# A change to a kernel

A Trainium2 kernel in raw Bass. Each change is traced through the code before it is run; then its result is given, and at the end why.

## The inputs

From the reference program:

~~~python
D_MODEL = 1024
BATCH = 1
SEQ = 1024
DEPTH = 1
DEC_BATCH = 1
DEC_SEQ = 64
PAST_LEN = 2048
CHUNK = 64
N_META = 16
EPS = 1e-6
D_POOL = D_MODEL // 2
POOL_WINDOWS = (2, 4, 8, 16)
N_POOL_GROUPS = len(POOL_WINDOWS)
POOL_GROUP_DIM = D_POOL // N_POOL_GROUPS
POOL_PAD = max(POOL_WINDOWS) - 1
GLA_HEADS = 4
GLA_DK = D_MODEL // 16
GLA_DV = D_MODEL // 8
D_QK = GLA_HEADS * GLA_DK
D_V = GLA_HEADS * GLA_DV
GATE_RANK = 16
GATE_TAU = 16.0
D_MIX = D_POOL + D_V
IN_SPLITS = (D_POOL, D_POOL + D_QK, D_POOL + 2 * D_QK, D_POOL + 2 * D_QK + D_V, D_POOL + 2 * D_QK + 2 * D_V)
D_IN = D_POOL + 2 * D_QK + 2 * D_V + GATE_RANK
N_GROUPS = 4
EXPERTS_PER_GROUP = 8
N_EXPERTS = N_GROUPS * EXPERTS_PER_GROUP
D_EXPERT = D_MODEL // 2
MOE_BLOCK = 128
kernel_name = 'hybrid_pool_gla_hiermoe_stream_step'
_drawn_inputs = setup_inputs
def setup_inputs(seed: int = 0) -> dict:
    key = jax.random.key(seed)
    ks = jax.random.split(key, 24)
    n = lambda i, shape: jax.random.normal(ks[i], shape, jnp.float32)
    return {
        'x_prompt': n(0, (BATCH, SEQ, D_MODEL)),
        'x_sample': n(1, (DEC_BATCH, DEC_SEQ, D_MODEL)),
        'state_pool': n(2, (DEPTH, DEC_BATCH, POOL_PAD, D_POOL)),
        'state_gla': n(3, (DEPTH, DEC_BATCH, GLA_HEADS, GLA_DK, GLA_DV)),
        'meta_tokens': n(4, (N_META, D_MODEL)),
        'norm_mix': 1.0 + 0.02 * n(5, (DEPTH, D_MODEL)),
        'w_in': n(6, (DEPTH, D_MODEL, D_IN)) * D_MODEL ** -0.5,
        'w_gate_up': n(7, (DEPTH, GATE_RANK, D_QK)) * GATE_RANK ** -0.5,
        'b_gate': 0.1 * n(8, (DEPTH, D_QK)),
        'w_pool': n(9, (DEPTH, N_POOL_GROUPS, POOL_GROUP_DIM, POOL_GROUP_DIM)) * POOL_GROUP_DIM ** -0.5,
        'pool_scale': 1.0 + 0.02 * n(10, (DEPTH, D_POOL)),
        'gla_norm': 1.0 + 0.02 * n(11, (DEPTH, D_V)),
        'w_out': n(12, (DEPTH, D_MIX, D_MODEL)) * D_MIX ** -0.5,
        'norm_ffn': 1.0 + 0.02 * n(13, (DEPTH, D_MODEL)),
        'w_router_group': n(14, (DEPTH, D_MODEL, N_GROUPS)) * D_MODEL ** -0.5,
        'b_router_group': 0.01 * n(15, (DEPTH, N_GROUPS)),
        'w_router_expert': n(16, (DEPTH, D_MODEL, N_EXPERTS)) * D_MODEL ** -0.5,
        'b_router_expert': 0.01 * n(17, (DEPTH, N_EXPERTS)),
        'w_expert_gate': n(18, (DEPTH, N_EXPERTS, D_MODEL, D_EXPERT)) * D_MODEL ** -0.5,
        'w_expert_up': n(19, (DEPTH, N_EXPERTS, D_MODEL, D_EXPERT)) * D_MODEL ** -0.5,
        'w_expert_down': n(20, (DEPTH, N_EXPERTS, D_EXPERT, D_MODEL)) * D_EXPERT ** -0.5,
        'norm_final': 1.0 + 0.02 * n(21, (D_MODEL,)),
    }
def setup_inputs(seed=0):
    import zlib
    import numpy as np
    out = dict(_drawn_inputs(seed))
    spreads = {}
    factors = {'gla_norm': 8.667,
     'b_router_group': 64.0,
     'b_router_expert': 5.051,
     'norm_final': 7.523,
     'pool_scale': 5.149,
     'norm_ffn': 2.994}
    for name, (base, spread) in spreads.items():
        noise = np.random.default_rng([zlib.crc32(name.encode()), seed]).standard_normal(out[name].shape)
        drawn = base * np.exp(spread * noise) if base else spread * noise
        out[name] = __import__('jax').numpy.asarray(drawn.astype(out[name].dtype))
    for name, factor in factors.items():
        out[name] = (out[name] * factor).astype(out[name].dtype)
    return out
~~~

## The kernel

This version passes the check below. Parts that the changes do not touch are left out, as marked.

~~~python
from contextlib import ExitStack
import concourse.bass as bass
from concourse import mybir
import numpy as np
F32 = mybir.dt.float32
BF16 = mybir.dt.bfloat16
I32 = mybir.dt.int32
ALU = mybir.AluOpType
ACT = mybir.ActivationFunctionType
AX = mybir.AxisListType
P = 128
D = 1024
KD = D // P
SEQ = 1024
SAMPLE = 64
CHUNK = 64
META = 16
PADS = CHUNK - META
TILES = (SAMPLE + PADS + META + SEQ) // P
# ... lines 20 to 36 left out
NE = GROUPS * PER_GROUP
# ... lines 38 to 40 left out
BLOCK = 96
TOKENS = SAMPLE + META + SEQ
PICKS = 2
EXTRA_PER_E = (TOKENS - 1) // BLOCK
EXTRA = (PICKS * TOKENS - 1) // BLOCK
PICK_ROWS = PICKS * TILES * P
EARLY_ROWS = PICK_ROWS - PICKS * P
OUT_ROWS = [SAMPLE] + [P] * (TILES - 1)
NO_ROW = 4096
# ... lines 50 to 56 stand in the diff
REST = D // 4
REST_AT = [(6, 0), (7, 0), (6, REST)]
# ... lines 59 to 65 stand in the diff
    COL[_n] = (_at, _at + _w)
    _at += _w
N_CONST = _at
def constants():
# ... lines 70 to 72 left out
    def put(name, v):
        c[:, COL[name][0]:COL[name][1]] = v
# ... lines 75 to 78 left out
    put("count_fix", np.concatenate([w / np.minimum(np.arange(META) + 1, w) for w in WINDOWS])[None, :])
    put("iota_block", (SPREAD * (np.arange(BLOCK) % RUN) + np.arange(BLOCK) // RUN)[None, :])
    put("iota_e", np.arange(NE)[None, :])
    put("first_g", GROUPS - np.arange(GROUPS)[None, :])
# ... lines 83 to 88 stand in the diff
    return c
def wait_parted(eng, sem, value, parted):
    eng.wait_ge(sem, value)
    if not isinstance(value, int):
        eng.sem_inc(parted, 1)
class Steps:
    def __init__(self, eng, sem):
        self.eng, self.sem, self.per, self.n, self.base = eng, sem, None, 0, 0
# ... lines 97 to 99 left out
    def __call__(self, ins):
        ins.then_inc(self.sem, 1)
        self.n += 1
    def settle(self):
        self.eng.wait_ge(self.sem, self.base + self.n)
    def then(self, ins):
        self(ins)
        self.settle()
    def end(self):
        assert self.per in (None, self.n)
        self.per = self.n
def build(nc, x_all, state_pool, state_gla, norm_mix, w_in, w_gate_up, b_gate, w_pool, pool_scale, gla_norm, w_out,
# ... lines 112 to 117 stand in the diff
            return ctx.enter_context(nc.sbuf_tensor(name, shape, dt))
        def sem(name):
            return ctx.enter_context(nc.semaphore(name))
# ... lines 121 to 132 left out
        cst = sb("cst", [P, N_CONST])
        def con(name, rows=P):
            return cst[0:rows, COL[name][0]:COL[name][1]]
        ident = con("ident")
# ... lines 137 to 139 left out
        before_bf = sb("before_bf", [P, P], BF16)
        causal_i = sb("causal_i", [P, P], I32)
        g_mix = sb("g_mix", [P, KD])
# ... lines 143 to 150 left out
        ss_own = sb("ss_own", [P, 3])
        b_r_sb = sb("b_r_sb", [P, NL])
        h_all = sb("h_all", [P, TILES, D])
# ... lines 154 to 184 left out
        hs = sb("hs", [P, KD, P])
        hss = sb("hss", [P, 1])
        hnT = sb("hnT", [P, KD, P])
# ... lines 188 to 200 left out
        prod = sb("prod", [P, PICKS, NE])
        prod_e = sb("prod_e", [P, PICKS, NE])
        at_rank = sb("at_rank", [P, PICKS, BLOCK])
        counts = sb("counts", [P, NE])
        token = sb("token", [P, PICKS])
        rk = sb("rk", [P, PICKS])
        rank_all = sb("rank_all", [P, TILES, PICKS])
        e_all = sb("e_all", [P, TILES, PICKS])
        gate_all = sb("gate_all", [P, TILES, PICKS])
        idx_f = sb("idx_f", [BLOCK, NE])
        idx_i = sb("idx_i", [BLOCK, NE], I32)
# ... lines 212 to 226 left out
        rows = [spare[0:BLOCK, 0:D], xs[0:BLOCK, :, :].rearrange("p k n -> p (k n)")]
        rowsT = [xnT[:, :, 0:BLOCK], hnT[:, :, 0:BLOCK]]
        first_bank = (bank[0], bank[5])
        first_sel = gate_work[:, 0, 0, 0:BLOCK]
        sig = mixT[:, 0:3, :].rearrange("p k n -> p (k n)")
        gs = mixT[:, 3:6, :].rearrange("p k n -> p (k n)")
        hid = [osq[:, 0:3, :].rearrange("p k n -> p (k n)"), silu_r[:, 0:3, :].rearrange("p k n -> p (k n)")]
# ... lines 234 to 241 stand in the diff
        x_lo = sb("x_lo", [P, EXTRA])
        x_hi = sb("x_hi", [P, EXTRA])
        x_at = sb("x_at", [P, 4])
        def lot(n):
            return arena[:, n * D:(n + 1) * D]
        y1 = [lot(2 * i) for i in range(TILES)]
# ... lines 248 to 254 stand in the diff
            setup_dve setup_pool w_up_zero z_ready qk_ready ge_ready eb_ready enb_ready edec_ready u_ready er_ready v_ready kz_ready
            osq_ready rs_ready xs_ready hs_ready rexp_ready
            xnT_ready ga_ready cum_ready dec_ready qi_ready ki_ready kdec_ready sums_ready pooled_ready silu_ready
# ... lines 258 to 264 stand in the diff
        g_in = [sem(f"g_in{b}") for b in range(2)]
        u_in = [sem(f"u_in{b}") for b in range(2)]
        d_in = [sem(f"d_in{b}") for b in range(2)]
# ... lines 268 to 274 stand in the diff
        GATE_SMALL, STATE_SMALL, LATE_SMALL = 1 + ZQ, 4, 7
# ... lines 276 to 279 left out
        @block.sync
# ... lines 281 to 287 stand in the diff
            ]
# ... lines 289 to 303 left out
            assert (len(gate_small), len(state_small), len(late_small)) == (GATE_SMALL, STATE_SMALL, LATE_SMALL)
# ... lines 305 to 313 stand in the diff
                load_w_in("w_u_in", U0, Q0)
                for out, src in state_small:
                    sp.dma_start(out, src).then_inc(s["state_small_in"], 16)
                load_w_in("w_r_in", R0, D_IN - ZC)
                sp.dma_start(h_all[:, 1, :], x_tiles[:, 1, :]).then_inc(s["x1_in"], 16)
                load_w_in("w_v_in", V0, R0)
                for out, src in late_small:
# ... lines 321 to 357 stand in the diff
            with sp.If(n_x > 0):
                with sp.Fori(0, EXTRA) as n:
                    with sp.If(n < n_x):
                        e = sp.value_load(steer[0:1, bass.ds(n + 1, 1)], min_val=0, max_val=NE - 1)
                        sp.dma_start(wg[0], w_eg[bass.ds(e * D, D), :].rearrange("(p k) n -> p k n", k=KD)).then_inc(s["x_w"], 16)
                        sp.dma_start(wu[0], w_eu[bass.ds(e * D, D), :].rearrange("(p k) n -> p k n", k=KD)).then_inc(s["x_w"], 16)
                        sp.dma_start(wd[0], w_ed[bass.ds(e * FF, FF), :].rearrange("(k p) n -> p k n", p=P)).then_inc(s["x_w"], 16)
                        wait_parted(sp, s["x_stored"], 16 * n + 16, s["parted"])
# ... lines 366 to 368 left out
            for i in range(TILES):
                for k, y in ((0, y1[i]), (1, y2[i])):
# ... lines 371 to 377 stand in the diff
                    sp.dma_start(y_prompt[(i - 1) * P:i * P, :], y2[i]).then_inc(s["outs_stored"], 16)
            sp.wait_ge(s["outs_stored"], 16 * (2 * PAIRS + 2 + TILES))
        @block.gpsimd
        def _(pool):
# ... lines 382 to 385 left out
            def windows(i, first=False):
                pool.wait_ge(s["u_ready"], i + 1)
                w = HIST + P
                g = s["pool_steps"]
                nc.gpsimd.tensor_tensor(sum2[:, :, 1:w], u_ext[:, :, 1:w], u_ext[:, :, 0:w - 1], ALU.add).then_inc(g, 1)
                pool.wait_ge(g, 3 * i + 1)
                nc.gpsimd.tensor_tensor(sum4[:, 1:, 3:w], sum2[:, 1:, 3:w], sum2[:, 1:, 1:w - 2], ALU.add).then_inc(g, 1)
                pool.wait_ge(g, 3 * i + 2)
# ... lines 394 to 417 stand in the diff
                    wait_parted(pool, ye_stored[b], 16 * t, s["parted"])
                nc.gpsimd.tensor_copy(pick_idx[b][:, :], idx_i[:, bass.ds(e, 1)]).then_inc(s["pick_idx_ready"], 1)
                wait_parted(pool, s["pick_idx_ready"], e + 1, s["parted"])
                wait_parted(pool, s["ye_ready"], YE_STEPS * (e + 1), s["parted"])
                nc.gpsimd.indirect_dma_start(y_dram, bass.IndirectOffsetOnAxis(ap=pick_idx[b][:, :], axis=0), ye[b], None,
                                             bounds_check=PICK_ROWS - 1, oob_is_err=False).then_inc(ye_stored[b], 16)
            pool.wait_ge(s["u_kept"], 2)
            pool.wait_ge(s["pooled_ready"], TILES)
            pool.memset(rows[0], 0.0).then_inc(s["first_rows_zero"], 1)
# ... lines 427 to 449 stand in the diff
            pool.wait_ge(s["pe_eT"], NE)
# ... lines 451 to 462 stand in the diff
        def _(act):
            A = nc.scalar.activation
            front = Steps(act, s["act_front"])
            back = Steps(act, s["act_back"])
            once = Steps(act, s["act_once"])
            final = Steps(act, s["act_fin"])
            def rstd(steps, x, squares, out):
# ... lines 470 to 472 left out
                wait_parted(act, steps.sem, steps.base + steps.n, s["parted"])
            def x_scale(steps, i, first=False):
                x = h_all[:, bass.ds(i, 1), :]
                if not first:
                    wait_parted(act, s["pe_xT"], 2 * i, s["parted"])
# ... lines 478 to 519 left out
            def front_end(i, first=False):
# ... lines 521 to 523 left out
                A(v_sb[:, :], bank[6][:, :], ACT.Copy).then_inc(s["v_ready"], 1)
                act.wait_ge(s["pe_kT"], i + 1)
                A(kz[:, :], bank[2][:, 0:PAIRS * P], ACT.Copy).then_inc(s["kz_ready"], 1)
# ... lines 527 to 529 left out
                for r in range(2):
                    A(osq[:, r::2, :], o_of(r), ACT.Square).then_inc(s["osq_ready"], 1)
            def back_h(j, first=False):
                act.wait_ge(s["h_added"], j + 1)
# ... lines 534 to 539 stand in the diff
                act.wait_ge(s["hs_ready"], j + 1)
                for k in range(PICKS):
                    act.dma_start(hn_dram[bass.ds(j * (PICKS * P) + k * P, P), :], hs[:, :, :].rearrange("p k n -> p (k n)")).then_inc(s["hn_stored"], 16)
            def back_o(j, steps=back):
# ... lines 544 to 546 left out
                A(flat, flat, ACT.Exp, scale=-0.5).then_inc(s["rs_ready"], 1)
            def back_router(j):
                act.wait_ge(s["logits_ready"], j + 1)
                A(eG[:, :], dG[:, :], ACT.Exp, accum_out=rt[:, 8:9]).then_inc(s["rexp_ready"], 1)
                A(rt[:, 9:10], rt[:, 7:8], ACT.Exp).then_inc(s["rexp_ready"], 1)
            def body(i, first=False, last=False, second=False):
                front.begin(i)
                front_z(i, first)
                if not first:
                    back.begin(i - 1)
                    back_o(i - 1)
                if second:
                    scale_w_out(2, KD - 1)
                if not (first or second):
                    back_router(i - 2)
                front_gates(i, first)
                if second:
                    scale_w_out(KD - 1, KD)
                front_u(i, first)
                if first:
                    act.wait_ge(s["x1_in"], 16)
                if second:
                    act.wait_ge(s["x_rest_in"], 16)
                if not last:
                    x_scale(front, i + 1)
                front_r(i, first)
                front_pool(i, first, mixT_last if last else mixT)
                if last:
                    front_end(i)
                    back_o(i, once)
                if not first:
                    back_h(i - 1, second)
                    back.end()
                if not last:
                    front_end(i, first)
                    front.end()
# ... lines 583 to 589 left out
            act.wait_ge(s["setup_dve"], 4)
# ... lines 591 to 593 left out
            act.wait_ge(s["late_small_in"], 16 * LATE_SMALL)
# ... lines 595 to 601 left out
            once.then(A(ss_own[:, 0:1], ss_own[:, 0:1], ACT.Identity, bias=eps[:, 0:1]))
            back_router(j - 1)
# ... lines 604 to 617 stand in the diff
                act.wait_ge(s["pe_g"], e + 1)
                if not (first and b == 0):
                    act.wait_ge(s["hid_ready"], 2 * e)
                A(sig[:, 0:NH], bank[2 + b][:, 0:NH], ACT.Exp, scale=-1.0).then_inc(s["sig_ready"], 1)
                act.wait_ge(s["pe_d"], e + 1)
                if not first:
                    act.wait_ge(ye_stored[b], 16 * t)
                for half in range(2):
                    A(ye[b][:, half * OWN:(half + 1) * OWN], bank[6 + half][0:BLOCK, 0:OWN], ACT.Copy).then_inc(s["ye_ready"], 1)
                for g, (n, c) in enumerate(REST_AT):
                    A(ye[b][g * TG:(g + 1) * TG, 2 * OWN:D], bank[n][BLOCK:P, c:c + REST], ACT.Copy).then_inc(s["ye_ready"], 1)
            act.wait_ge(s["hn_stored"], 16 * PICKS * TILES)
# ... lines 630 to 649 left out
            for i in range(TILES):
# ... lines 651 to 654 left out
                A(fss[0:r, i:i + 1], fss[0:r, i:i + 1], ACT.Exp, scale=-0.5).then_inc(s["frstd_ready"], 1)
        @block.vector
        def _(dve):
# ... lines 658 to 660 left out
            rank = Steps(dve, s["dve_rank"])
            once = Steps(dve, s["dve_once"])
            V.memset(one_dv[:, :], 1.0 / DV).then_inc(s["setup_dve"], 1)
            V.memset(ones_bf[:, :], 1.0).then_inc(s["setup_dve"], 1)
            V.memset(counts[:, :], 0.0).then_inc(s["setup_dve"], 1)
            V.memset(eps[:, :], EPS).then_inc(s["setup_dve"], 1)
# ... lines 667 to 676 stand in the diff
                    dve.wait_ge(s["pe_v"], i)
                for half in range(2):
                    dve.wait_ge(s["pe_xT"], 2 * i + half + 1)
                    k = slice(half * KD // 2, (half + 1) * KD // 2)
                    V.tensor_tensor(xnT[:, k, :], bank[half][:, :].rearrange("p (k n) -> p k n", n=P),
                                    g_mix[:, k].unsqueeze(2).to_broadcast([P, KD // 2, P]), ALU.mult).then_inc(s["xnT_ready"], 1)
# ... lines 683 to 708 left out
            def front_pool(i, first=False):
# ... lines 710 to 717 left out
                for g in range(NG):
                    src = sum2 if g in (0, 2) else sum4
# ... lines 720 to 829 left out
            def back_weights(j):
                dve.wait_ge(s["rexp_ready"], 2 * j + 2)
                rank.then(V.tensor_scalar(rt[:, 4:5], rt[:, 9:10], 1.0, rt[:, 8:9], ALU.add, ALU.mult))
                rank.then(V.reciprocal(rt[:, 5:6], rt[:, 4:5]))
# ... lines 834 to 839 stand in the diff
                rank(V.tensor_tensor(counts[:, :], bank[7][:, 128:128 + NE], counts[:, :], ALU.add))
                Mk = M[:, :, :, :].rearrange("p k g e -> p k (g e)")
                rank(V.tensor_tensor(prod[:, :, :], Mk, R[:, :].unsqueeze(1).to_broadcast([P, PICKS, NE]), ALU.mult))
# ... lines 843 to 854 stand in the diff
                rank(V.tensor_tensor(M_tok[:, :, :], Mk, token[:, :].unsqueeze(2).to_broadcast([P, PICKS, NE]), ALU.mult))
                first_of_tile = rt[:, 10:11]
                rank.then(V.tensor_tensor(first_of_tile, Mk[:, 0, 0:1], Mk[:, 1, 0:1], ALU.add))
                dve.wait_ge(s["pe_rank"], j + 1)
                rank.then(V.tensor_tensor(R[:, :], bank[7][:, 64:64 + NE], counts[:, :], ALU.add))
                V.tensor_scalar(first_sel, con("iota_block"), R[:, 0:1], first_of_tile, ALU.is_equal, ALU.mult).then_inc(s["first_sel_ready"], 1)
                rank(V.tensor_tensor(counts[:, :], bank[7][:, 128:128 + NE], counts[:, :], ALU.add))
                rank.then(V.tensor_tensor(prod[:, :, :], Mk, R[:, :].unsqueeze(1).to_broadcast([P, PICKS, NE]), ALU.mult))
                rank.then(V.tensor_reduce(rk[:, :], prod[:, :, :], AX.X, ALU.add))
                rank(V.tensor_scalar(at_rank[:, 0, :], con("iota_block"), rk[:, 0:1], None, ALU.is_equal))
                V.tensor_scalar(at_rank[:, 1, :], con("iota_block"), rk[:, 1:2], None, ALU.is_equal).then_inc(s["onehot_ready"], 1)
# ... lines 866 to 871 stand in the diff
                V.tensor_tensor(idx_f[:, :], idx_f[:, :], bank[7][0:BLOCK, 192:192 + NE], ALU.add).then_inc(s["idx_added"], 1)
            def body(i, first=False, last=False, second=False, third=False):
                ranking = not (first or second)
                front.begin(i)
                if not first:
                    back.begin(i - 1)
                    back_o(i - 1)
                front_gates(i, first)
                if ranking:
                    rank.begin(i - 2)
                    back_rank(i - 2, third)
                front_decays(i, first)
                if ranking:
                    back_idx(i - 2)
                    back_weights(i - 2)
                if first:
                    dve.wait_ge(s["pe_hist_T"], 1)
                    V.tensor_copy(u_ext[:, :, 0:HIST], bank[7][:, 0:NG * HIST].rearrange("p (g n) -> p g n", g=NG)).then_inc(s["history_in"], 1)
                    dve.wait_ge(s["state_small_in"], 16 * STATE_SMALL)
                    dve.wait_ge(s["history_in"], 1)
                front_pool(i, first)
                front_silu(i)
                if not (first or last):
                    back_h(i - 1)
                    back_turned(i - 1, second)
                if not last:
                    x_turned(i + 1)
                front_gla(i, first)
# ... lines 900 to 906 stand in the diff
            dve.wait_ge(s["late_small_in"], 16 * LATE_SMALL)
            body(1, second=True)
# ... lines 909 to 933 left out
            V.tensor_copy(first_idx[:, :], idx_f[:, 0:1]).then_inc(s["first_idx_ready"], 1)
# ... lines 935 to 940 left out
            def rows_turned(e, b, halves=range(2)):
                for half in halves:
                    if isinstance(e, int) and e == 0 and half == 0:
# ... lines 944 to 949 stand in the diff
                                    g_ffn[:, k].unsqueeze(2).to_broadcast([P, KD // 2, BLOCK]), ALU.mult).then_inc(s["eT_ready"], 1)
# ... lines 951 to 953 left out
            V.tensor_tensor(idx_i[:, :], idx_f[:, :], bank[7][0:BLOCK, 192:192 + NE], ALU.add).then_inc(s["idx_ready"], 1)
# ... lines 955 to 958 left out
            def expert(t, b, last=False):
                e = 2 * t + b
                moe.begin(e)
                dve.wait_ge(s["sig_ready"], e + 1)
# ... lines 963 to 968 left out
                    V.tensor_tensor(hid[b][:, part], bank[4 + half][:, 0:NH // 2], gs[:, part], ALU.mult).then_inc(s["hid_ready"], 1)
# ... lines 970 to 993 left out
                st(V.tensor_tensor(own_x[:, :, :], con("iota_x").unsqueeze(2).to_broadcast([P, EXTRA, NE]),
                                   upto[:, :].unsqueeze(1).to_broadcast([P, EXTRA, NE]), ALU.is_ge))
# ... lines 996 to 1008 left out
            once.then(V.tensor_copy(token[:, :], con("pick")))
# ... lines 1010 to 1014 left out
                st(V.tensor_scalar(x_lo[:, :], con("edge_x"), x_at[:, 0:1], None, ALU.is_le))
                st(V.tensor_scalar(x_hi[:, :], con("edge_x"), float(BLOCK), x_at[:, 0:1], ALU.add, ALU.is_gt))
                st(V.tensor_tensor(x_lo[:, :], x_lo[:, :], x_hi[:, :], ALU.mult))
                st(V.tensor_tensor(x_hi[:, :], x_lo[:, :], con("edge_x"), ALU.mult))
# ... lines 1019 to 1062 left out
                                       op0=ALU.mult, op1=ALU.add).then_inc(s["fin_ready"], 1)
            def normalize(i):
# ... lines 1065 to 1071 stand in the diff
                if i:
                    normalize(i - 1)
            normalize(TILES - 1)
        @block.tensor
        def _(pe):
            mm = nc.tensor.matmul
# ... lines 1078 to 1246 left out
            def body(i, first=False, second=False, last=False):
                ranking = not (first or second)
                proj_z(i, first)
                proj_qk_gate(i, first)
                if ranking:
                    ranks(i - 2)
                proj_u(i, first)
                if first:
                    pe.wait_ge(s["state_small_in"], 16 * STATE_SMALL)
                    turn_history()
                if ranking:
                    mark(i - 2)
                proj_r(i, first)
                if not (first or last):
                    project_out(i - 1)
                    pool_mix(i)
                proj_v(i, 0, 6, first)
                if first or last:
                    pool_mix(i)
                if not (first or last):
                    turn_h(i - 1)
                proj_v(i, 6, KD)
                if not last:
                    if not first:
                        pe.wait_ge(s["hnT_ready"], 2 * i)
                    turn_x(i + 1)
                turn_k(i)
                scores(i)
                chunk_products(i)
                if last:
                    pe.wait_ge(s["mixo_ready"], i)
                    for k in range(KD):
                        out_step(0, k, bank[0], mixT)
                elif not first:
                    router(i - 1)
# ... lines 1282 to 1291 stand in the diff
                body(i)
            body(TILES - 1, last=True)
# ... lines 1294 to 1313 left out
            done.then_inc(s["pe_half_out"], 1)
# ... lines 1315 to 1317 left out
            router_own(1).then_inc(s["pe_router"], 1)
# ... lines 1319 to 1321 left out
                    last = turn(bank[4 + 2 * n][0:HIST, g * P:(g + 1) * P], u_keep[:, n, g, :], P)
# ... lines 1323 to 1329 stand in the diff
                    mm(first_bank[half][:, k * BLOCK:(k + 1) * BLOCK], rows[0][:, c:c + P], ident[0:BLOCK, 0:BLOCK], start=k == 0, stop=False,
                       skip_group_check=True)
# ... lines 1332 to 1334 left out
            pe.wait_ge(s["hs_ready"], TILES)
# ... lines 1336 to 1342 stand in the diff
            last.then_inc(s["pe_eT"], 1)
# ... lines 1344 to 1347 left out
            def turn_rows(e, b, count):
                pe.wait_ge(rows_in[b], count)
                for half in range(2):
                    for k in range(4):
                        c = (4 * half + k) * P
                        last = turn(bank[half][:, k * BLOCK:(k + 1) * BLOCK], rows[b][:, c:c + P], BLOCK)
                last.then_inc(s["pe_eT"], 1)
# ... lines 1355 to 1382 left out
            def expert(t, b, last=False):
                e = 2 * t + b
                first = isinstance(e, int) and e == 0
                pe.wait_ge(s["eT_ready"], 1 if first else 2 * e + 2)
                pe.wait_ge(g_in[b], 16 * t + 16)
                up(bank[2 + b], wg[b], b, first=first).then_inc(s["pe_g"], 1)
                pe.wait_ge(u_in[b], 16 * t + 16)
                if first:
                    pe.wait_ge(s["pool_out_ready"], 2)
# ... lines 1392 to 1398 stand in the diff
                    pe.wait_ge(s["ye_ready"], YE_STEPS * e)
                down(b).then_inc(s["pe_d"], 1)
# ... lines 1401 to 1409 left out
            pe.wait_ge(s["ye_ready"], YE_STEPS * NE)
# ... lines 1411 to 1430 left out
def kernel(**inputs):
# ... lines 1432 to 1435 left out
    pads = np.zeros((PADS, D), np.float32)
# ... lines 1437 to 1470 left out
~~~

## The check

Each version is built for the chip and then run in the instruction-level simulator with its race detector on. The run must end, and the outputs must be finite and agree with the reference within bounds. A version can fail by a data race, a semaphore race, a deadlock, NaN or inf, wrong values, a read of memory that it has not written, or a refusal by the build. The simulator fills memory that was never written with NaN and refuses most reads of bytes that still belong to an earlier tile. The race detector takes semaphore waits and drains, with what follows from them, as order. Queue order serves between TensorE's matmuls and transposes, except in the row-tile case below; on another engine it does not order a compute instruction's write after an earlier compute instruction's read, whatever the distance. It also counts as data races, when nothing orders them, two engines on one PSUM bank and 32-partition quadrant, reads included; two matmuls from different row tiles of one tiling mode into one bank and quadrant; and two Pool instructions in which different Q7 cores both read or both write the same 16 partitions, the cores being counted from each operand's start partition. A wait on an engine's compute instruction covers its earlier compute instructions. Most reads of SBUF or PSUM bytes last written under another tensor's name are refused, padding included.

## Change 1, to the kernel above

~~~diff
--- before.py
+++ after.py
@@ -50,7 +50,7 @@
 SPREAD = 16
 RUN = BLOCK // SPREAD
 BIG = 3.0e38
-START_BUSY, ROWS_BUSY = 36, 44
+START_BUSY, ROWS_BUSY = 54, 44
 TG = 32
 TGS = BLOCK // TG
 OWN = 3 * D // 8
@@ -59,7 +59,7 @@
 assert TGS * TG == BLOCK == P - TG and 2 * OWN + REST == D
 _WIDTHS = [("ident", P), ("keep", PAIRS * P), ("causal", P), ("before", P), ("count_fix", NG * META),
            ("iota_block", BLOCK), ("iota_e", NE), ("first_g", GROUPS), ("first_e", PER_GROUP), ("pick", PICKS),
-           ("valid", 1), ("block_edge", EXTRA_PER_E), ("iota_x", EXTRA), ("edge_x", EXTRA)]
+           ("valid", 1), ("pad_row", 1), ("rank_edge", RUN - 1), ("block_edge", EXTRA_PER_E), ("iota_x", EXTRA), ("edge_x", EXTRA)]
 COL = {}
 _at = 0
 for _n, _w in _WIDTHS:
@@ -83,6 +83,8 @@
     put("first_e", PER_GROUP - np.arange(PER_GROUP)[None, :])
     put("pick", p + P * np.arange(PICKS)[None, :] - NO_ROW)
     put("valid", (p < SAMPLE) | (p >= SAMPLE + PADS))
+    put("pad_row", NO_ROW * (1 - ((p < SAMPLE) | (p >= SAMPLE + PADS))))
+    put("rank_edge", SPREAD * (1 + np.arange(RUN - 1))[None, :])
     put("block_edge", BLOCK * (1 + np.arange(EXTRA_PER_E))[None, :])
     put("iota_x", np.arange(EXTRA)[None, :])
     put("edge_x", BLOCK * np.arange(EXTRA)[None, :])
@@ -112,6 +114,7 @@
           norm_ffn, w_router, b_router, w_eg, w_eu, w_ed, norm_final, const,
           y_prompt, y_sample, pool_prompt, gla_prompt, pool_sample, gla_sample):
     hn_dram = nc.dram_tensor("hn_rows", (PICK_ROWS, D), F32, kind="Internal").ap()
+    block_dram = nc.dram_tensor("block_rows", (NE * BLOCK, D), F32, kind="Internal").ap()
     y_dram = nc.dram_tensor("pick_rows", (PICK_ROWS, D), F32, kind="Internal").ap()
     with ExitStack() as ctx:
         def sb(name, shape, dt=F32):
@@ -234,8 +237,13 @@
         ye = [v_spare[0:BLOCK, :], hs[0:BLOCK, :, :].rearrange("p k n -> p (k n)")]
         NH = KF * BLOCK
         assert NH <= 3 * P
+        rk_over = sb("rk_over", [P, PICKS])
+        slot_of = sb("slot_of", [P, PICKS])
+        slot_i = sb("slot_i", [P, PICKS], I32)
+        slot_last = sb("slot_last", [P, PICKS], I32)
+        hs_last = hnT
         first_idx = sb("first_idx", [BLOCK, 1], I32)
-        rows_idx = [sb(f"rows_idx{b}", [BLOCK, 1], I32) for b in range(2)]
+        x_rows_idx = sb("x_rows_idx", [BLOCK, 1], I32)
         pick_idx = [sb(f"pick_idx{b}", [BLOCK, 1], I32) for b in range(2)]
         idx_xf = sb("idx_xf", [BLOCK, EXTRA])
         idx_xi = sb("idx_xi", [BLOCK, EXTRA], I32)
@@ -248,7 +256,7 @@
         y2 = [lot(2 * i + 1) for i in range(TILES)]
         g_fin = lot(2 * TILES)
         fss = sb("fss", [P, TILES])
-        names = ("""consts_in gate_small_in state_small_in late_small_in xs_half_ready history_in x0_in x1_in x_rest_in w_z_in w_qk_in w_u_in w_r_in w_v_in
+        names = ("""ident_in consts_in gate_small_in state_small_in late_small_in xs_half_ready history_in x0_in x1_in x_rest_in w_z_in w_qk_in w_u_in w_r_in w_v_in
             w_out_in w_out_scaled hn_stored
             pe_xT pe_z pe_gate pe_qk pe_u pe_r pe_v pe_pool pe_kT pe_scores pe_kv pe_o pe_ones pe_wout pe_hT
             pe_router pe_rank pe_idx first_idx_ready first_sel_ready first_rows_zero pe_half_out pe_own_T pe_first_rows pe_hist_T pe_small_T
@@ -258,7 +266,7 @@
             mixp_ready mixo_ready h_added hnT_ready logits_ready routes_ready onehot_ready sc_ready sB_ready sA_ready idx_added
             u_kept own_added own_rstd_ready s_sample_ready pool_out_ready outs_stored idx_ready slots_ready
             parted dve_front dve_back dve_back_o dve_rank dve_once dve_moe dve_fin act_front act_back act_once act_fin history_kept pool_steps
-            pe_eT pe_g pe_u2 pe_d sig_ready hid_ready eT_ready ye_ready row_idx_ready
+            pe_eT pe_g pe_u2 pe_d sig_ready hid_ready eT_ready ye_ready blocks_zero first_rows_in slot_ready sorted_stored
             x_tab_dve x_tab_pe x_idx_ready x_w x_rows x_pe x_dve x_act x_stored x_pool pick_idx_ready
             fin_ready frstd_ready g_fin_in""").split()
         s = {n: sem(n) for n in names}
@@ -268,7 +276,7 @@
         rows_in = [sem(f"rows_in{b}") for b in range(2)]
         ye_stored = [sem(f"ye_stored{b}") for b in range(2)]
         y_in = [sem(f"y_in{i}") for i in range(TILES)]
-        out_ready = [sem(f"out_ready{i}") for i in range(TILES)]
+        out_ready = sem("out_ready")
         w_in_v = w_in.rearrange("(p k) n -> p k n", k=KD)
         ZQ = 4
         ZC = P // ZQ
@@ -281,7 +289,7 @@
         def _(sp):
             x_tiles = x_all.rearrange("(t p) n -> p t n", p=P)
             sp.dma_start(h_all[:, 0, :], x_tiles[:, 0, :]).then_inc(s["x0_in"], 16)
-            sp.dma_start(cst[:, :], const).then_inc(s["consts_in"], 16)
+            sp.dma_start(ident, const[:, COL["ident"][0]:COL["ident"][1]]).then_inc(s["ident_in"], 16)
             gate_small = [
                 (b_gate_sb[:, :], b_gate.rearrange("(g p) -> p g", p=P)),
                 *[(w_up_sb[q * ZC + ZC - RANK:(q + 1) * ZC, :], w_gate_up) for q in range(ZQ)],
@@ -305,9 +313,10 @@
             def load_w_in(name, a, b):
                 sp.dma_start(w_in_sb[:, :, a:b], w_in_v[:, :, a:b]).then_inc(s[name], 16)
             with nc.allow_non_contiguous_dma("vectors of a few elements per partition"):
-                sp.dma_start(g_mix[:, :], norm_mix.rearrange("(p k) -> p k", k=KD)).then_inc(s["consts_in"], 16)
+                sp.dma_start(g_mix[:, :], norm_mix.rearrange("(p k) -> p k", k=KD)).then_inc(s["ident_in"], 16)
                 load_w_in("w_z_in", D_IN - ZC, D_IN)
                 load_w_in("w_qk_in", Q0, V0)
+                sp.dma_start(cst[:, COL["ident"][1]:], const[:, COL["ident"][1]:]).then_inc(s["consts_in"], 16)
                 sp.wait_ge(s["w_up_zero"], 1)
                 for out, src in gate_small:
                     sp.dma_start(out, src).then_inc(s["gate_small_in"], 16)
@@ -321,37 +330,55 @@
                     sp.dma_start(out, src).then_inc(s["late_small_in"], 16)
             sp.dma_start(w_out_sb, w_out.rearrange("(k p) n -> p k n", p=P)).then_inc(s["w_out_in"], 16)
             sp.dma_start(h_all[:, 2:, :], x_tiles[:, 2:, :]).then_inc(s["x_rest_in"], 16)
+            sp.dma_start(block_dram.rearrange("(a b) n -> a b n", b=PADS),
+                         x_all[SAMPLE:SAMPLE + PADS, :].unsqueeze(0).to_broadcast([NE * BLOCK // PADS, PADS, D])).then_inc(s["blocks_zero"], 16)
             sp.wait_ge(s["s_sample_ready"], 1)
             with nc.allow_non_contiguous_dma("state of the sample"):
                 for p in range(PAIRS):
                     sp.dma_start(gla_sample[2 * p:2 * p + 2].rearrange("h k v -> (h k) v"), s_sample[:, p, :]).then_inc(s["outs_stored"], 16)
-            def load_weights(t, b):
-                e = 2 * t + b
+            def load_gate(e, b):
                 sp.dma_start(wg[b], w_eg[bass.ds(e * D, D), :].rearrange("(p k) n -> p k n", k=KD)).then_inc(g_in[b], 16)
-                if isinstance(t, int) and b == 1:
-                    sp.wait_ge(s["pe_half_out"], 2)
-                    sp.wait_ge(s["hn_stored"], 16 * PICKS * TILES)
-                if not isinstance(t, int):
-                    sp.wait_ge(s["pe_u2"], 2 * (e - 1))
+            def load_up(e, b):
                 sp.dma_start(wu[b], w_eu[bass.ds(e * D, D), :].rearrange("(p k) n -> p k n", k=KD)).then_inc(u_in[b], 16)
-                if isinstance(t, int) and b == 1:
-                    sp.wait_ge(rows_in[1], 16)
-                if not isinstance(t, int):
-                    sp.wait_ge(s["pe_d"], e - 1)
+            def load_down(e, b):
                 sp.dma_start(wd[b], w_ed[bass.ds(e * FF, FF), :].rearrange("(k p) n -> p k n", p=P)).then_inc(d_in[b], 16)
+            def load_rows(e, b):
+                sp.dma_start(rows[b], block_dram[bass.ds(e * BLOCK, BLOCK), :]).then_inc(rows_in[b], 16)
             sp.wait_ge(s["pe_v"], TILES)
-            load_weights(0, 0)
-            load_weights(0, 1)
+            load_gate(0, 0)
+            load_up(0, 0)
+            load_down(0, 0)
+            load_gate(1, 1)
+            sp.wait_ge(s["pe_half_out"], 2)
+            sp.wait_ge(s["hn_stored"], 16 * PICKS * TILES)
+            load_up(1, 1)
+            sp.wait_ge(s["sorted_stored"], 16 * PICKS * TILES)
+            load_rows(1, 1)
+            load_down(1, 1)
             sp.wait_ge(s["sA_ready"], TILES)
             for p in range(PAIRS):
                 sp.dma_start(gla_prompt[2 * p:2 * p + 2].rearrange("h k v -> (h k) v"), sA[:, p, :]).then_inc(s["outs_stored"], 16)
             sp.wait_ge(s["pool_out_ready"], 2)
             sp.dma_start(pool_sample, pool_out[0]).then_inc(s["outs_stored"], 16)
             sp.dma_start(pool_prompt, pool_out[1]).then_inc(s["outs_stored"], 16)
-            with sp.Fori(1, NE // 2) as t:
-                for b in range(2):
-                    sp.wait_ge(s["pe_g"], 2 * t + b - 1)
-                    load_weights(t, b)
+            sp.wait_ge(s["pe_eT"], 1)
+            load_rows(2, 0)
+            def load_expert(t, b, last=False):
+                e = 2 * t + b
+                sp.wait_ge(s["pe_g"], e - 1)
+                load_gate(e, b)
+                sp.wait_ge(s["pe_u2"], 2 * (e - 1))
+                load_up(e, b)
+                if not last:
+                    sp.wait_ge(s["pe_eT"], e)
+                    load_rows(e + 1, 1 - b)
+                sp.wait_ge(s["pe_d"], e - 1)
+                load_down(e, b)
+            with sp.Fori(1, NE // 2 - 1) as t:
+                load_expert(t, 0)
+                load_expert(t, 1)
+            load_expert(NE // 2 - 1, 0)
+            load_expert(NE // 2 - 1, 1, last=True)
             sp.wait_ge(s["slots_ready"], 1)
             n_x = sp.value_load(steer[0:1, 0:1], min_val=0, max_val=EXTRA)
             sp.wait_ge(s["pe_d"], NE)
@@ -371,7 +398,7 @@
                     at_row = (PICKS * i + k) * P
                     sp.dma_start(y[0:OUT_ROWS[i], :], y_dram[at_row:at_row + OUT_ROWS[i], :]).then_inc(y_in[i], 16)
             for i in range(TILES):
-                sp.wait_ge(out_ready[i], 1)
+                sp.wait_ge(out_ready, i + 1)
                 if i == 0:
                     sp.dma_start(y_sample, y2[i][0:SAMPLE, :]).then_inc(s["outs_stored"], 16)
                 else:
@@ -394,24 +421,19 @@
                 nc.gpsimd.tensor_tensor(sum2[:, 2:, 7:w], sum4[:, 2:, 7:w], sum4[:, 2:, 3:w - 4], ALU.add).then_inc(g, 1)
                 pool.wait_ge(g, 3 * i + 3)
                 nc.gpsimd.tensor_tensor(sum4[:, 3:, 15:w], sum2[:, 3:, 15:w], sum2[:, 3:, 7:w - 8], ALU.add).then_inc(s["sums_ready"], 1)
+            def sort(j, index, src):
+                wait_parted(pool, s["slot_ready"], j + 1, s["parted"])
+                for k in range(PICKS):
+                    nc.gpsimd.indirect_dma_start(block_dram, bass.IndirectOffsetOnAxis(ap=index[:, k:k + 1], axis=0),
+                                                 src[:, :, :].rearrange("p k n -> p (k n)"), None,
+                                                 bounds_check=NE * BLOCK - 1, oob_is_err=False).then_inc(s["sorted_stored"], 16)
             pool.wait_ge(s["history_in"], 1)
             windows(0)
-            with pool.Fori(1, TILES) as i:
+            windows(1)
+            pool.wait_ge(s["blocks_zero"], 16)
+            with pool.Fori(2, TILES) as i:
+                sort(i - 2, slot_i, hs)
                 windows(i)
-            def gather(t, b):
-                e = 2 * t + b
-                rows_of = hn_dram
-                if isinstance(t, int) and e == 0:
-                    index = first_idx[:, :]
-                    rows_of = hn_dram[0:EARLY_ROWS, :]
-                elif isinstance(t, int):
-                    index = idx_i[:, e:e + 1]
-                else:
-                    index = rows_idx[b][:, :]
-                    nc.gpsimd.tensor_copy(index, idx_i[:, bass.ds(e, 1)]).then_inc(s["row_idx_ready"], 1)
-                    wait_parted(pool, s["row_idx_ready"], e - 3, s["parted"])
-                nc.gpsimd.indirect_dma_start(rows[b], None, rows_of, bass.IndirectOffsetOnAxis(ap=index, axis=0),
-                                             bounds_check=(EARLY_ROWS if isinstance(t, int) and e == 0 else PICK_ROWS) - 1, oob_is_err=False).then_inc(rows_in[b], 16)
             def scatter(t, b, first=False):
                 e = 2 * t + b
                 if not first:
@@ -427,23 +449,17 @@
             pool.wait_ge(s["first_rows_zero"], 1)
             pool.wait_ge(s["hn_stored"], 16 * PICKS * (TILES - 1))
             pool.wait_ge(s["first_idx_ready"], 1)
-            gather(0, 0)
+            nc.gpsimd.indirect_dma_start(rows[0], None, hn_dram[0:EARLY_ROWS, :], bass.IndirectOffsetOnAxis(ap=first_idx[:, :], axis=0),
+                                         bounds_check=EARLY_ROWS - 1, oob_is_err=False).then_inc(s["first_rows_in"], 16)
+            sort(TILES - 2, slot_i, hs)
+            pool.wait_ge(s["hs_ready"], TILES)
+            sort(TILES - 1, slot_last, hs_last)
             pool.wait_ge(s["idx_ready"], 1)
-            pool.wait_ge(s["hn_stored"], 16 * PICKS * TILES)
-            gather(0, 1)
-            pool.wait_ge(s["pe_eT"], 1)
-            gather(1, 0)
-            pool.wait_ge(s["pe_eT"], 2)
-            gather(1, 1)
             scatter(0, 0, first=True)
             scatter(0, 1, first=True)
-            with pool.Fori(2, NE // 2) as t:
-                for b in range(2):
-                    wait_parted(pool, s["pe_eT"], 2 * t + b - 1, s["parted"])
-                    gather(t, b)
-                    scatter(t - 1, b)
-            for b in range(2):
-                scatter(NE // 2 - 1, b)
+            with pool.Fori(1, NE // 2) as t:
+                scatter(t, 0)
+                scatter(t, 1)
             pool.wait_ge(s["slots_ready"], 1)
             n_x = pool.value_load(steer[0:1, 0:1], min_val=0, max_val=EXTRA)
             pool.wait_ge(s["x_idx_ready"], 1)
@@ -451,12 +467,12 @@
             with pool.If(n_x > 0):
                 with pool.Fori(0, EXTRA) as n:
                     with pool.If(n < n_x):
-                        nc.gpsimd.tensor_copy(rows_idx[0][:, :], idx_xi[:, bass.ds(n, 1)]).then_inc(s["x_pool"], 1)
+                        nc.gpsimd.tensor_copy(x_rows_idx[:, :], idx_xi[:, bass.ds(n, 1)]).then_inc(s["x_pool"], 1)
                         wait_parted(pool, s["x_pool"], n + 1, s["parted"])
-                        nc.gpsimd.indirect_dma_start(rows[0], None, hn_dram, bass.IndirectOffsetOnAxis(ap=rows_idx[0][:, :], axis=0),
+                        nc.gpsimd.indirect_dma_start(rows[0], None, hn_dram, bass.IndirectOffsetOnAxis(ap=x_rows_idx[:, :], axis=0),
                                                      bounds_check=PICK_ROWS - 1, oob_is_err=False).then_inc(s["x_rows"], 16)
                         wait_parted(pool, s["x_act"], (1 + YE_STEPS) * (n + 1), s["parted"])
-                        nc.gpsimd.indirect_dma_start(y_dram, bass.IndirectOffsetOnAxis(ap=rows_idx[0][:, :], axis=0), ye[0], None,
+                        nc.gpsimd.indirect_dma_start(y_dram, bass.IndirectOffsetOnAxis(ap=x_rows_idx[:, :], axis=0), ye[0], None,
                                                      bounds_check=PICK_ROWS - 1, oob_is_err=False).then_inc(s["x_stored"], 16)
                         wait_parted(pool, s["x_stored"], 16 * n + 16, s["parted"])
         @block.scalar
@@ -534,6 +550,7 @@
                 if not first:
                     act.wait_ge(s["pe_hT"], 2 * j)
                     wait_parted(act, s["hn_stored"], 16 * PICKS * j, s["parted"])
+                    wait_parted(act, s["sorted_stored"], 16 * PICKS * j, s["parted"])
                 h = h_all[:, bass.ds(j, 1), :]
                 rstd(back, h.rearrange("p a n -> p (a n)"), hs[:, :, :].rearrange("p k n -> p (k n)"), hss[:, 0:1])
                 A(hs[:, :, :], h.rearrange("t a (p k) -> t (a k) p", k=KD), ACT.Copy, scale=hss[:, 0:1]).then_inc(s["hs_ready"], 1)
@@ -604,14 +621,14 @@
             own_squares(1)
             once.then(A(ss_own[:, 2:3], ss_own[:, 1:2], ACT.Ln, bias=ss_own[:, 0:1]))
             A(ss_own[:, 2:3], ss_own[:, 2:3], ACT.Exp, scale=-0.5).then_inc(s["own_rstd_ready"], 1)
-            act.wait_ge(s["pe_hT"], 2 * j)
+            act.wait_ge(s["pe_router"], TILES)
             act.wait_ge(s["hn_stored"], 16 * PICKS * j)
             act.wait_ge(s["own_rstd_ready"], 1)
-            A(hs[:, :, :], h_all[:, j:j + 1, :].rearrange("t a (p k) -> t (a k) p", k=KD), ACT.Copy, scale=ss_own[:, 2:3]).then_inc(s["hs_ready"], 1)
+            A(hs_last[:, :, :], h_all[:, j:j + 1, :].rearrange("t a (p k) -> t (a k) p", k=KD), ACT.Copy, scale=ss_own[:, 2:3]).then_inc(s["hs_ready"], 1)
             act.wait_ge(s["hs_ready"], j + 1)
             for k in range(PICKS):
                 at_row = (PICKS * j + k) * P
-                act.dma_start(hn_dram[at_row:at_row + P, :], hs[:, :, :].rearrange("p k n -> p (k n)")).then_inc(s["hn_stored"], 16)
+                act.dma_start(hn_dram[at_row:at_row + P, :], hs_last[:, :, :].rearrange("p k n -> p (k n)")).then_inc(s["hn_stored"], 16)
             back_router(j)
             def expert(t, b, first=False):
                 e = 2 * t + b
@@ -667,10 +684,6 @@
             dve.wait_ge(s["act_once"], 3)
             V.tensor_scalar(xs[:, KD // 2:, :], h_all[:, 0, :].rearrange("t (p k) -> t k p", k=KD)[:, KD // 2:, :], xss[:, 0:1], None,
                             ALU.mult).then_inc(s["xs_half_ready"], 1)
-            dve.wait_ge(s["consts_in"], 32)
-            V.tensor_copy(before_bf[:, :], con("before")).then_inc(s["setup_dve"], 1)
-            V.tensor_copy(causal_i[:, :], con("causal")).then_inc(s["setup_dve"], 1)
-            V.tensor_copy(token[:, :], con("pick")).then_inc(s["setup_dve"], 1)
             V.memset(idx_f[:, :], float(NO_ROW)).then_inc(s["idx_added"], 1)
             def x_turned(i, first=False):
                 if not first:
@@ -834,6 +847,18 @@
                 gates = gate_all[:, bass.ds(j, 1), :].rearrange("p a k -> p (a k)")
                 rank(V.tensor_copy(gates[:, 0:1], rt[:, 5:6]))
                 rank(V.tensor_tensor(gates[:, 1:2], rt[:, 5:6], rt[:, 9:10], ALU.mult))
+            def block_slots(e_of, out, pads=None):
+                rank.then(V.tensor_scalar(rk_over[:, :], rk[:, :], float(BLOCK), float(NO_ROW), ALU.is_ge, ALU.mult))
+                if pads is not None:
+                    once.then(V.tensor_scalar(rk_over[:, :], rk_over[:, :], pads, None, ALU.add))
+                past = prod[:, :, 0:RUN - 1]
+                rank.then(V.tensor_tensor(past, rk[:, :].unsqueeze(2).to_broadcast([P, PICKS, RUN - 1]),
+                                          con("rank_edge").unsqueeze(1).to_broadcast([P, PICKS, RUN - 1]), ALU.is_ge))
+                rank.then(V.tensor_reduce(slot_of[:, :], past, AX.X, ALU.add))
+                rank.then(V.scalar_tensor_tensor(out=rk_over[:, :], in0=slot_of[:, :], scalar=float(1 - SPREAD * RUN), in1=rk_over[:, :],
+                                                 op0=ALU.mult, op1=ALU.add))
+                rank.then(V.scalar_tensor_tensor(out=slot_of[:, :], in0=rk[:, :], scalar=float(RUN), in1=rk_over[:, :], op0=ALU.mult, op1=ALU.add))
+                V.scalar_tensor_tensor(out=out[:, :], in0=e_of, scalar=float(BLOCK), in1=slot_of[:, :], op0=ALU.mult, op1=ALU.add).then_inc(s["slot_ready"], 1)
             def back_rank(j, first=False):
                 dve.wait_ge(s["pe_rank"], j + 1)
                 rank.then(V.tensor_tensor(R[:, :], bank[7][:, 64:64 + NE], counts[:, :], ALU.add))
@@ -843,12 +868,16 @@
                 rank.then(V.tensor_tensor(prod_e[:, :, :], Mk, con("iota_e").unsqueeze(1).to_broadcast([P, PICKS, NE]), ALU.mult))
                 rank.then(V.tensor_reduce(rk[:, :], prod[:, :, :], AX.X, ALU.add))
                 rank(V.tensor_copy(rank_all[:, bass.ds(j, 1), :].rearrange("p a k -> p (a k)"), rk[:, :]))
-                rank(V.tensor_reduce(e_all[:, bass.ds(j, 1), :].rearrange("p a k -> p (a k)"), prod_e[:, :, :], AX.X, ALU.add))
+                e_of = e_all[:, bass.ds(j, 1), :].rearrange("p a k -> p (a k)")
+                rank(V.tensor_reduce(e_of, prod_e[:, :, :], AX.X, ALU.add))
                 if not first:
                     dve.wait_ge(s["pe_idx"], j)
                 for k in range(PICKS):
                     rank(V.tensor_scalar(at_rank[:, k, :], con("iota_block"), rk[:, k:k + 1], None, ALU.is_equal))
                 V.tensor_tensor(M_tok[:, :, :], Mk, token[:, :].unsqueeze(2).to_broadcast([P, PICKS, NE]), ALU.mult).then_inc(s["onehot_ready"], 1)
+                if not first:
+                    dve.wait_ge(s["sorted_stored"], 16 * PICKS * j)
+                block_slots(e_of, slot_i, con("pad_row") if first else None)
             def last_rank(j):
                 Mk = M[:, :, :, :].rearrange("p k g e -> p k (g e)")
                 dve.wait_ge(s["pe_idx"], j)
@@ -866,6 +895,7 @@
                 rank(V.tensor_tensor(prod_e[:, :, :], Mk, con("iota_e").unsqueeze(1).to_broadcast([P, PICKS, NE]), ALU.mult))
                 rank.then(V.tensor_copy(rank_all[:, j, :], rk[:, :]))
                 rank.then(V.tensor_reduce(e_all[:, j, :], prod_e[:, :, :], AX.X, ALU.add))
+                block_slots(e_all[:, j, :], slot_last)
             def back_idx(j):
                 dve.wait_ge(s["pe_idx"], j + 1)
                 rank(V.tensor_scalar(token[:, :], token[:, :], float(PICKS * P), None, ALU.add))
@@ -900,7 +930,12 @@
                 front_state(i, first)
                 if not (first or last):
                     back_route(i - 1, second)
+            dve.wait_ge(s["ident_in"], 32)
             x_turned(0, True)
+            dve.wait_ge(s["consts_in"], 16)
+            V.tensor_copy(before_bf[:, :], con("before")).then_inc(s["setup_dve"], 1)
+            V.tensor_copy(causal_i[:, :], con("causal")).then_inc(s["setup_dve"], 1)
+            V.tensor_copy(token[:, :], con("pick")).then_inc(s["setup_dve"], 1)
             dve.wait_ge(s["gate_small_in"], 16 * GATE_SMALL)
             body(0, first=True)
             front.per = front.n
@@ -944,6 +979,9 @@
                         dve.wait_ge(s["pe_first_rows"], 1)
                     else:
                         dve.wait_ge(s["pe_eT"], e + 1)
+                    if isinstance(e, int) and e == 1 and half == 0:
+                        dve.wait_ge(s["hn_stored"], 16 * PICKS * TILES)
+                        dve.wait_ge(s["sorted_stored"], 16 * PICKS * TILES)
                     k = slice(half * KD // 2, (half + 1) * KD // 2)
                     got = first_bank[half] if isinstance(e, int) and e == 0 else bank[half]
                     V.tensor_tensor(rowsT[b][:, k, :], got[:, 0:4 * BLOCK].rearrange("p (k n) -> p k n", n=BLOCK),
@@ -1065,7 +1103,7 @@
                 dve.wait_ge(s["frstd_ready"], i + 1)
                 r = OUT_ROWS[i]
                 V.scalar_tensor_tensor(out=y2[i][0:r, :], in0=y1[i][0:r, :], scalar=fss[0:r, i:i + 1], in1=g_fin[0:r, :],
-                                       op0=ALU.mult, op1=ALU.mult).then_inc(out_ready[i], 1)
+                                       op0=ALU.mult, op1=ALU.mult).then_inc(out_ready, 1)
             dve.wait_ge(s["g_fin_in"], 16)
             for i in range(TILES):
                 combine(i)
@@ -1282,10 +1320,10 @@
                 outputs(i, first)
             pe.wait_ge(s["setup_dve"], 2)
             keep_busy(START_BUSY)
-            pe.wait_ge(s["consts_in"], 32)
+            pe.wait_ge(s["ident_in"], 32)
             turn_x(0, True)
+            body(0, first=True)
             pe.wait_ge(s["setup_dve"], 7)
-            body(0, first=True)
             pe.wait_ge(s["late_small_in"], 16 * LATE_SMALL)
             body(1, second=True)
             with pe.Fori(2, TILES - 1) as i:
@@ -1323,7 +1361,7 @@
             last.then_inc(s["pe_small_T"], 1)
             keep_busy(ROWS_BUSY)
             pe.wait_ge(s["setup_pool"], 3)
-            pe.wait_ge(rows_in[0], 16)
+            pe.wait_ge(s["first_rows_in"], 16)
             for half in range(2):
                 for k in range(4):
                     c = (4 * half + k) * P
@@ -1336,7 +1374,7 @@
             pe.wait_ge(s["first_sel_ready"], 1)
             for half in range(2):
                 for k in range(4):
-                    last = mm(first_bank[half][:, k * BLOCK:(k + 1) * BLOCK], hs[:, 4 * half + k, :], first_sel, start=False, stop=True,
+                    last = mm(first_bank[half][:, k * BLOCK:(k + 1) * BLOCK], hs_last[:, 4 * half + k, :], first_sel, start=False, stop=True,
                               skip_group_check=True)
                 if half == 0:
                     last.then_inc(s["pe_first_rows"], 1)
@@ -1392,7 +1430,7 @@
                 for half in range(2):
                     up(bank[4 + half], wu[b], b, HALVES[half]).then_inc(s["pe_u2"], 1)
                 if not last:
-                    turn_rows(e + 1, 1 - b, 16 * (t + b) + 16)
+                    turn_rows(e + 1, 1 - b, 16 * t + 16)
                 pe.wait_ge(d_in[b], 16 * t + 16)
                 pe.wait_ge(s["hid_ready"], 2 * e + 2)
                 if not (isinstance(t, int) and e == 0):
~~~

### Trace

1. Diff in order.
- START_BUSY becomes 54. Constants gain pad_row (1) and rank_edge (RUN-1). block_dram [3072, 1024] is new.
- rk_over, slot_of, slot_i and slot_last are new. hs_last aliases hnT. x_rows_idx replaces rows_idx.
- Semaphores: ident_in, blocks_zero, first_rows_in, slot_ready and sorted_stored are added. row_idx_ready goes, and the out_ready list becomes one.
- SP: the constants load is split, block_dram is filled, expert loads are reordered, and rows come by plain DMA from block_dram.
- Pool: sort() scatters hs into block_dram, and the gathers go except the first and the one in the `n_x` loop.
- ACT: back_h gains a sorted_stored wait, and the last tile's normalized rows go to hs_last.
- DVE: block_slots, moved constant copies, and two waits in rows_turned. PE: waits and row counts change.

2. Constants. `1 - (bool array)` with a Python int is integer arithmetic, so pad_row is 4096 for p in 64..111, else 0. rank_edge is 16, 32, 48, 64, 80, five wide. Both fit their columns. ident_in takes two DMAs, 32, matching the waits of PE and DVE. consts_in now takes one, and DVE waits 16.

3. Does anything in body(0) use unready constants? x_turned(0) uses g_mix, and turn_x uses ident, both under ident_in. DVE waits consts_in 16 and makes before_bf, causal_i and token before its body(0). PE needs ones_bf, covered by `setup_dve` 2. PE reaches ranks(i-2) only from i=2, after `setup_dve` 7, now after body(0). The left-out PE lines of body(0) cannot be checked for a direct cst read. ACT's wait for setup_dve 4 still means the four memsets.

4. Fill. 3072/48 = 64, so the destination is [64, 48, 1024] and the source is x_all rows 64..111 repeated, the zero pads. Each destination element is named once. Pool waits `blocks_zero` 16 before the first sort, so each scatter follows the fill.

5. Slot arithmetic. iota_block[n] = 16*(n%6) + n//6, so rank r sits in slot 6*(r%16) + r//16 = 6r - 95q with q = r//16. block_slots forms q as a count of edges, multiplies it by 1-96 = -95, then adds 6r and 96e. r=0 gives 0, r=17 gives 7, and r=95 gives 570-475 = 95. For r=96: 576-475+4096 = 4197, above 3071, and skipped. Pad tokens in tile 0 get +4096 and are skipped too. The order matches idx_i, which the scatter to y_dram uses.

6. DVE hazards in block_slots. Each dependent pair has a `rank.then` or `once.then` between. prod is overwritten only after the reduce that read it was settled. Five rank steps are added both in back_rank and in last_rank, and the pad step uses `once`, so `per` stays equal. The final instruction reads slot_of; slot_of's next writer comes after later rank settles, which cover it. It writes slot_i, which in-flight scatters read: `dve.wait_ge(s["sorted_stored"], 16 * PICKS * j)` closes that.

7. Sort loop. TILES = 9. Pool runs windows 0 and 1, then i=2..8 sorts 0..6, then sorts 7 and 8: 9*32 = 288, the value SP and DVE wait for. At i=2, sort(0) waits slot_ready 1, issued by DVE body(2) in back_rank(0), before its front_pool wants windows(2). Thus no cycle. ACT's back_h(1) waits 32, which sort(0) supplies. For j=7, DVE waits 224, the sorts in the loop.

8. Can a partial count satisfy a wait? The Trainium skill's DMA page warns that DMAs sharing a semaphore can fill each other's counts. At a wait for 32j only sorts 0..j-1 can be in flight: sort(j) needs slot_ready j+1, which needs hs of tile j and DVE past its own wait. Sorts 7 and 8 may overlap, but only 288, the full total, is waited for then.

9. Does Pool see hs written? slot_ready follows pe_rank, which follows the router on turned hs; the order is transitive. The next write to hs waits 16*PICKS*j on both hn_stored and sorted_stored. For tile 8 Pool waits `hs_ready` TILES itself.

10. hs_last on hnT. ACT waits pe_router TILES, so the routers have finished with hnT if each tile increments once, as `router_own(1).then_inc(s["pe_router"], 1)` suggests; the other increments are left out. That router needs own-tile turns, not hs_last, since own_rstd is applied later, so no cycle shows. PE then waits hs_ready 9 and multiplies hs_last.

11. rowsT[1] is hnT[:, :, 0:96]. Is it overwritten under readers? DVE at e=1 waits pe_eT 2, which covers the first-row matmuls, then hn_stored 288 and sorted_stored 288, which cover ACT's and Pool's DMAs. ye[1] on hs follows through eT_ready, PE and pe_d.

12. First expert. Pool gathers rows[0] with first_rows_in and PE waits that. rows_in[0] therefore starts with expert 2: at e=1 PE waits 16*0+16. At t=0, b=0 it waits rows_in[1] 16. At t=1: expert 3 needs 32 on rows_in[1], expert 4 needs 32 on rows_in[0]. All match the loads.

13. SP row buffers. load_rows(2, 0) waits pe_eT 1, after PE has read rows[0]. e=2: pe_eT 2, row 3 into rows[1], freed by turn 2. e=3: pe_eT 3, row 4 into rows[0], freed by turn 3. e=30: row 31; e=31 none. Middle e=16: pe_eT 16 frees rows[1] for 17. Reads of block_dram follow sorted_stored 288.

14. SP order for deadlock. Expert e needs row e+1, issued after pe_g e-1, pe_u2 2(e-1) and pe_eT e; all come from expert e-1 or earlier. Weights keep pe_g, pe_u2 and pe_d guards for buffer b. wd[1] now waits sorted_stored 288 instead of rows_in[1], also after the last ranking; its alias is left out.

15. Removed Pool gathers. The scatter loop runs t=1..15, with ye_stored 16*t, pick_idx_ready e+1 and idx_ready intact. Two scatters of distinct slots in one block_dram run together; valid indices are unique by expert and rank. x_rows_idx is rewritten after x_stored.

16. out_ready. DVE increments once per tile in order and SP waits i+1. Semaphores net four fewer. SBUF growth is a few dozen bytes.

17. No printed line yields a failure. The riskiest access is DVE's write of rowsT[1] over hs_last while scatters read it; `dve.wait_ge(s["sorted_stored"], 16 * PICKS * TILES)` closes it. Residual risk lies in left-out lines, such as a PE read of constants in body(0). The forecast is a pass.

Verdict before the run: it passes the check (chance of passing: 77 in 100).

### Result

The version passed the check.

## Why change 1 passed

A near version failed with a semaphore race:

~~~text
SemaphoreRace: Activation (I-811) increments semaphore 117:hn_stored from 256 to 272 and is not ordered after Pool (I-355)'s wait for it >= 256, which can be met by Activation (I-791) (incremented it to 240), Activation (I-792) (incremented it to 256) and also by Activation (I-792) (incremented it to 256) and this update: on hardware the wait may pass after either.
~~~

From that version to this one (the hunks that bear on the fault; 7 others are left out):

~~~diff
--- before.py
+++ after.py
@@ -622,4 +623,5 @@
             A(ss_own[:, 2:3], ss_own[:, 2:3], ACT.Exp, scale=-0.5).then_inc(s["own_rstd_ready"], 1)
             act.wait_ge(s["pe_router"], TILES)
+            act.wait_ge(s["hn_stored"], 16 * PICKS * j)
             act.wait_ge(s["own_rstd_ready"], 1)
             A(hs_last[:, :, :], h_all[:, j:j + 1, :].rearrange("t a (p k) -> t (a k) p", k=KD), ACT.Copy, scale=ss_own[:, 2:3]).then_inc(s["hs_ready"], 1)
~~~

The easiest place to break was `hn_stored` around the last tile. Pool starts the early gather after `pool.wait_ge(s["hn_stored"], 16 * PICKS * (TILES - 1))`, which is 256. The change moves the last normalized tile to `hs_last`, so ACT's wait for earlier stores is no longer needed to protect `hs` and looks removable.

The near version lacked `act.wait_ge(s["hn_stored"], 16 * PICKS * j)`. The message names the pair: I-811 raises `hn_stored` from 256 to 272 and is not ordered after Pool's wait I-355 for 256. That wait should be met by I-791 and I-792, which reach 240 and 256. I-811 is likely the first of the two `hn_dram` stores of tile 8.

With j = 8, the kept line makes ACT itself see 256 before it writes `hs_last` and issues those stores. The eight earlier tiles' 16 stores are then complete, so no increment of tile 8 can help meet Pool's wait. The deciding rule comes from the message: a later update that can also meet a wait must be ordered after that wait, or else after the increments that the wait counts.

The Trainium skill's DMA page gives the chip reason: DMAs in flight on one semaphore can fill each other's counts. The early gather could then read `hn_dram` rows not yet landed; no chip run is shown (not run).

The trace in hindsight. The forecast was right. No single step decided the pass; steps 5, 8, 12 and 13 close real risks: slot order, the `sorted_stored` counts, the `rows_in` counts and row-buffer reuse. Recounts agree: 9 * 32 = 288, 16 * 2 * 7 = 224, 570 - 475 = 95, 576 - 475 + 4096 = 4197.

The main gap is `hn_stored`. Step 8 asks about partial counts only for `sorted_stored`, and step 10 covers the `hs_last` write through `pe_router` without quoting ACT's wait for 256. The risk shown by the near run was therefore not examined.

Step 3 (PE reads of constants in `body(0)`), step 10 (the other `pe_router` increments) and step 14 (the alias of `wd[1]`) rested on left-out lines; the pass settles these for the simulator.

To carry over. When a change moves a DMA source to another buffer, check every wait on the shared completion semaphore before dropping the issuing engine's own wait: it may also keep later stores from meeting another engine's wait for an intermediate count.
